# A change to a kernel

A Trainium2 kernel in Tile. Each change is traced through the code before it is run; then its result is given, and at the end why.

## The inputs

From the reference program:

~~~python
D_MODEL = 1024
BATCH = 1
SEQ = 256
DEPTH = 2
HEAD_DIM = 64
N_MIXERS = 4
GROUP_WIDTH = D_MODEL // N_MIXERS
N_HEADS = GROUP_WIDTH // HEAD_DIM
ROPE_THETA = 10000.0
EPS = 1e-6
Q_BLOCK = 128
NEG_INF = -1e30
NSA_CMP_LEN = 32
NSA_CMP_STRIDE = 16
NSA_SLC_LEN = 64
NSA_TOP_N = 16
NSA_WINDOW = 512
NSA_FORCED_LOCAL = 2
DIFF_HALF = HEAD_DIM // 2
MLSTM_CHUNK = 64
MLSTM_CONV = 4
DILATED_PATTERNS = ((128, 1), (512, 4), (2048, 16))
DILATED_PAD = 2048
D_FF = ((8 * D_MODEL + 3 * 256 - 1) // (3 * 256)) * 256
IN_SPLITS = (
    GROUP_WIDTH,
    HEAD_DIM, HEAD_DIM,
    HEAD_DIM, HEAD_DIM,
    HEAD_DIM, HEAD_DIM,
    3 * N_HEADS,
    GROUP_WIDTH, GROUP_WIDTH, GROUP_WIDTH,
    GROUP_WIDTH, GROUP_WIDTH,
    N_HEADS, N_HEADS, GROUP_WIDTH,
    GROUP_WIDTH, GROUP_WIDTH, GROUP_WIDTH,
)
D_IN = sum(IN_SPLITS)
kernel_name = 'hybrid_nsa_diff_mlstm_dilated_trunk'
_drawn_inputs = setup_inputs
def setup_inputs(seed: int = 0) -> dict:
    key = jax.random.key(seed)
    k = jax.random.split(key, 20)
    f32 = jnp.float32
    def normal(kk, shape, scale):
        return jax.random.normal(kk, shape, f32) * scale
    def gain(kk, shape):
        return 1.0 + 0.02 * jax.random.normal(kk, shape, f32)
    forget_bias = jnp.linspace(3.0, 6.0, N_HEADS, dtype=f32)
    mlstm_gate_b = jnp.stack([normal(k[10], (DEPTH, N_HEADS), 0.1),
                              forget_bias + normal(k[11], (DEPTH, N_HEADS), 0.1)], axis=1)
    return {
        'x': normal(k[0], (BATCH, SEQ, D_MODEL), 1.0),
        'norm_mix': gain(k[1], (DEPTH, D_MODEL)),
        'w_in': normal(k[2], (DEPTH, D_MODEL, D_IN), D_MODEL ** -0.5),
        'nsa_cmp_pos': normal(k[3], (DEPTH, 2, NSA_CMP_LEN, HEAD_DIM), 0.1),
        'nsa_cmp_w': normal(k[4], (DEPTH, 2, NSA_CMP_LEN * HEAD_DIM, HEAD_DIM), (NSA_CMP_LEN * HEAD_DIM) ** -0.5),
        'diff_lambda': normal(k[5], (DEPTH, 4, DIFF_HALF), 0.1),
        'diff_norm': gain(k[6], (DEPTH, HEAD_DIM)),
        'mlstm_conv_w': normal(k[7], (DEPTH, MLSTM_CONV, GROUP_WIDTH), MLSTM_CONV ** -0.5),
        'mlstm_conv_b': normal(k[8], (DEPTH, GROUP_WIDTH), 0.02),
        'mlstm_wq': normal(k[9], (DEPTH, N_HEADS, HEAD_DIM, HEAD_DIM), HEAD_DIM ** -0.5),
        'mlstm_wk': normal(k[12], (DEPTH, N_HEADS, HEAD_DIM, HEAD_DIM), HEAD_DIM ** -0.5),
        'mlstm_gate_b': mlstm_gate_b,
        'mlstm_norm': gain(k[13], (DEPTH, GROUP_WIDTH)),
        'w_out': normal(k[14], (DEPTH, D_MODEL, D_MODEL), D_MODEL ** -0.5),
        'norm_ffn': gain(k[15], (DEPTH, D_MODEL)),
        'w_gate': normal(k[16], (DEPTH, D_MODEL, D_FF), D_MODEL ** -0.5),
        'w_up': normal(k[17], (DEPTH, D_MODEL, D_FF), D_MODEL ** -0.5),
        'w_down': normal(k[18], (DEPTH, D_FF, D_MODEL), D_FF ** -0.5),
        'norm_final': gain(k[19], (D_MODEL,)),
    }
def setup_inputs(seed=0):
    import zlib
    import numpy as np
    out = dict(_drawn_inputs(seed))
    spreads = {}
    factors = {'diff_norm': 4.89,
     'mlstm_conv_b': 4.437,
     'mlstm_norm': 7.387,
     'norm_ffn': 2.781,
     'norm_final': 7.98,
     'nsa_cmp_pos': 3.115}
    for name, (base, spread) in spreads.items():
        noise = np.random.default_rng([zlib.crc32(name.encode()), seed]).standard_normal(out[name].shape)
        drawn = base * np.exp(spread * noise) if base else spread * noise
        out[name] = jnp.asarray(drawn.astype(out[name].dtype))
    for name, factor in factors.items():
        out[name] = (out[name] * factor).astype(out[name].dtype)
    return out
~~~

## The kernel

This version passes the check below. Parts that the changes do not touch are left out, as marked.

~~~python
import math
from contextlib import ExitStack
import numpy as np
import concourse.bass as bass
import concourse.tile as tile
from concourse import mybir
from concourse._compat import with_exitstack
F32 = mybir.dt.float32
F32R = mybir.dt.float32r
BF = mybir.dt.bfloat16
AF = mybir.ActivationFunctionType
OP = mybir.AluOpType
AX = mybir.AxisListType
PSUM = bass.MemoryType.PSUM
P = 128
SEQ = 256
D = 1024
NH = 4
HD = 64
KB = D // P
D_IN = 2964
D_FF = 2816
# ... lines 23 to 29 stand in the diff
            ag=(640, 12), bq=(652, 256), bk=(908, 256), bv=(1164, 256), cu=(1420, 256), cv=(1676, 256),
            ci=(1932, 4), cf=(1936, 4), co=(1940, 256), dq=(2196, 256), dk=(2452, 256), dv=(2708, 256))
_ORDER = ['aq', 'ks', 'kw', 'kc', 'vc', 'vs', 'vw', 'ag', 'ci', 'cf', 'cu', 'cv', 'co',
          'bq', 'bk', 'dq', 'dk', 'bv', 'dv']
COL = {}
_c = 0
for _n in _ORDER:
    COL[_n] = _c
    _c += _SRC[_n][1]
# ... lines 39 to 51 stand in the diff
for _n, _w in _KB.items():
    BOFF[_n] = _c
# ... lines 54 to 64 stand in the diff
    ps = ctx.enter_context(tc.tile_pool(name="ps", bufs=1, space=PSUM))
    def mmbank(name):
        return ps.tile([P, 512], F32, name=name, tag="mm", bufs=4)
    def aux(name):
        return ps.tile([P, 512], F32, name=name, tag="aux", bufs=3)
    def pvbank(name):
        return ps.tile([P, 512], F32, name=name, tag="pv", bufs=1)
    xs = const.tile([P, 2, D], F32, name="xs")
    ident = const.tile([P, P], F32, name="ident")
# ... lines 74 to 84 stand in the diff
        return kbt[:, BOFF[n]:BOFF[n] + _KB[n]]
    bigp = ctx.enter_context(tc.tile_pool(name="bigp", bufs=1))
# ... lines 87 to 103 stand in the diff
    G.memset(uT[:, :, 0:3], 0.0)
    v1c = const.tile([P, 2, NH, HD + 1], F32, name="v1c")
    v1d = const.tile([P, 2, NH, HD + 1], F32, name="v1d")
    for v in (v1c, v1d):
        G.memset(v[:, :, :, HD:HD + 1], 1.0)
# ... lines 109 to 119 stand in the diff
        nc.sync.dma_start(rw, bcast(rowp[l]))
        d['gateb'] = rw[:, 0:8]
        d['mnorm'] = rw[:, 8:264]
        d['lamv'] = rw[:, 264:392].rearrange("p (a b) -> p a b", a=4)
        d['dnorm'] = rw[:, 392:456]
        lam_init = 0.8 - 0.6 * math.exp(-0.3 * l)
        lp = par.tile([P, 2, 32], F32, name="lp")
        ls = par.tile([P, 2], F32, name="ls")
        V.tensor_tensor(out=lp, in0=d['lamv'][:, 0:4:2, :], in1=d['lamv'][:, 1:4:2, :], op=OP.mult)
        V.tensor_reduce(out=ls, in_=lp, op=OP.add, axis=AX.X)
        le = par.tile([P, 2], F32, name="le")
        S.activation(le, ls, AF.Exp)
        d['nlam'] = par.tile([P, 1], F32, name="nlam")
        V.scalar_tensor_tensor(out=d['nlam'], in0=le[:, 1:2], scalar=-lam_init, in1=le[:, 0:1],
                               op0=OP.add, op1=OP.subtract)
        d['subg'] = par.tile([P, HD], F32, name="subg")
# ... lines 136 to 151 stand in the diff
        T.matmul(acc, xh, wl, start=False, stop=False)
        T.matmul(acc, xl, wh, start=False, stop=last)
    def rstd_of(ms, shape, name):
        e = sm.tile([P] + shape, F32, name=name + "e")
        r = sm.tile([P] + shape, F32, name=name)
        n = 1
        for s in shape:
            n *= s
        G.tensor_scalar(e, ms, EPS, None, op0=OP.add)
        nh = nhalf[:, :n]
        if len(shape) == 2:
# ... lines 163 to 187 stand in the diff
        w = 2 * hd
        t2 = w512("rope2")[:, :n * w].rearrange("p (n w) -> p n w", n=n)
        eng.tensor_tensor(out=dst, in0=zsrc, in1=c[:, None, :].to_broadcast([P, n, w]), op=OP.mult)
# ... lines 191 to 196 left out
        for a, b, out in twice:
            bc = [P, b - a, 2, w]
            eng.tensor_tensor(out=out.rearrange("p (n c w) -> p n c w", c=2, w=w),
                              in0=dst[:, a:b, None, :].to_broadcast(bc), in1=t2[:, a:b, None, :].to_broadcast(bc),
# ... lines 201 to 246 stand in the diff
                T.transpose(pq[:, b * SEQ + t * P:b * SEQ + (t + 1) * P], zc('aq', t, 256)[:, b * P:(b + 1) * P], ident)
        q0 = q512("q0")
        S.activation(q0, heads(pq, 2), AF.Copy, scale=0.125)
# ... lines 250 to 254 left out
        gs = work.tile([P, 2, 12], F32, name="gs")
        S.activation(gs, z[:, :, COL['ag']:COL['ag'] + 12], AF.Tanh, scale=0.5)
        V.tensor_scalar(gs, gs, 0.5, 0.5, op0=OP.mult, op1=OP.add)
        def m4(n):
            return kc(n).rearrange("p (t n) -> p t n", t=2)
        cs = work.tile([P, 2, NH, NCMP], F32, name="cs")
# ... lines 261 to 263 left out
            V.tensor_tensor(out=cs[:, t], in0=pcv[:, t], in1=m4('cadd')[:, t, None, :].to_broadcast([P, NH, NCMP]),
                            op=OP.add)
        V.tensor_reduce(out=nm, in_=cs, op=OP.max, axis=AX.X)
        V.tensor_tensor(out=cs, in0=cs, in1=nm[:, :, :, None].to_broadcast([P, 2, NH, NCMP]), op=OP.subtract)
        S.activation(cs, cs, AF.Exp)
        for t in range(2):
            V.tensor_tensor(out=cs[:, t], in0=cs[:, t], in1=m4('c01')[:, t, None, :].to_broadcast([P, NH, NCMP]),
                            op=OP.mult)
        zz = sm.tile([P, 2, NH], F32, name="czz")
        V.tensor_reduce(out=zz, in_=cs, op=OP.add, axis=AX.X)
        V.tensor_scalar(zz, zz, 1e-30, None, op0=OP.max)
        V.reciprocal(out=zz, in_=zz)
        V.tensor_tensor(out=zz, in0=zz, in1=gs[:, :, 0:4], op=OP.mult)
        V.tensor_tensor(out=cs, in0=cs, in1=zz[:, :, :, None].to_broadcast([P, 2, NH, NCMP]), op=OP.mult)
# ... lines 278 to 289 stand in the diff
            ra = w512("ra")[:, 0:384]
            qd = w512("qd")
# ... lines 292 to 298 left out
        qs = [q512("qTa", F32R) for _ in range(2)]
        kh = q512("kTa", F32R).rearrange("p s (m k) -> p s m k", m=2)
        kl = q512("kTa", F32R)[0:64].rearrange("p s (m k) -> p s m k", m=2)
        for i in range(2):
            p3 = heads(pr[i], 2)
            S.activation(qs[i], p3, AF.Copy, scale=0.125)
            V.scalar_tensor_tensor(out=qs[i][64:P], in0=p3[64:P], scalar=0.125, in1=qs[i][64:P].bitcast(F32),
                                   op0=OP.mult, op1=OP.subtract)
# ... lines 307 to 319 stand in the diff
                        bank = aux("sa")
                    off = 0 if t else b * 256
                    sc = bank[:, off:off + 256 * ns]
                    qh = qs[h // 2][:, h % 2, t * P:(t + 1) * P]
                    T.matmul(sc, qh, kh[:, 0:ns].rearrange("p s m k -> p (s m k)"), start=True, stop=False)
# ... lines 325 to 360 stand in the diff
        V.tensor_tensor(out=gt, in0=z[:, :, ci:ci + 8], in1=d['gateb'][:, None, :].to_broadcast([P, 2, 8]), op=OP.add)
        fa = sm.tile([P, 2, NH], F32, name="fa")
        S.activation(fa, gt[:, :, 4:8], AF.Abs)
        S.activation(fa, fa, AF.Exp, scale=-1.0)
        w = sm.tile([P, 2, NH], F32, name="lw")
        V.tensor_scalar(w, fa, 2.0, None, op0=OP.add)
        V.reciprocal(out=w, in_=w)
        V.tensor_tensor(out=w, in0=w, in1=fa, op=OP.mult)
        w2 = sm.tile([P, 2, NH], F32, name="lw2")
        V.tensor_tensor(out=w2, in0=w, in1=w, op=OP.mult)
        pl = sm.tile([P, 2, NH], F32, name="lpl")
# ... lines 372 to 374 left out
        V.scalar_tensor_tensor(out=pl, in0=pl, scalar=1.0, in1=w, op0=OP.add, op1=OP.mult)
        lf = sm.tile([P, 2, NH], F32, name="lf")
        V.tensor_scalar(lf, gt[:, :, 4:8], 0.0, None, op0=OP.min)
        V.scalar_tensor_tensor(out=lf, in0=pl, scalar=-2.0, in1=lf, op0=OP.mult, op1=OP.add)
        pg = aux("gT")
        for t in range(2):
# ... lines 381 to 389 stand in the diff
        V.scalar_tensor_tensor(out=nml[:, 0:256], in0=rM, scalar=-1.0, in1=nmh[:, 0:256].bitcast(F32),
                               op0=OP.mult, op1=OP.subtract)
# ... lines 392 to 408 left out
        cw = d['conv']
# ... lines 410 to 415 left out
        S.activation(th, uc, AF.Tanh, scale=0.5)
        V.scalar_tensor_tensor(out=uc, in0=th, scalar=1.0, in1=uc, op0=OP.add, op1=OP.mult)
# ... lines 418 to 452 left out
        V.scalar_tensor_tensor(out=og, in0=og, scalar=1.0, in1=d['hgh'][:, None, :].to_broadcast([P, 2, 256]),
                               op0=OP.add, op1=OP.mult)
        for t in range(2):
# ... lines 456 to 464 left out
            p4 = heads(po[:, 0:260], 4)
# ... lines 466 to 469 left out
            hh = w256("hh")
            V.tensor_tensor(out=hh, in0=p4[:, :, 0:HD], in1=den[:, :, None].to_broadcast([P, NH, HD]), op=OP.mult)
            sq = w256("hsq")
            S.activation(sq, hh, AF.Square, scale=0.125)
            ms = sm.tile([P, NH], F32, name="hms")
# ... lines 475 to 481 stand in the diff
        pk = aux("kT" + tag)
        for t in range(2):
            rr = w512("rqk")
# ... lines 485 to 490 left out
        S.activation(qT, heads(pq, 2), AF.Copy, scale=scale)
        V.tensor_copy(kT.rearrange("p b t -> p (b t)"), pk)
        return qT, kT
    def mixer_b(l, z, d, o):
        qT, kT = qk_T(z, COL['bq'], 16, 16, 32.0 ** -0.5, "b", G)
        for t in range(2):
# ... lines 497 to 515 left out
                V.tensor_scalar(zb[:, 1], zb[:, 1], d['nlam'], None, op0=OP.mult)
# ... lines 517 to 526 left out
            po = pvbank("ob")
# ... lines 528 to 531 left out
            p4 = heads(po[:, 0:256], 4)
            sq = w256("bsq")
            S.activation(sq, p4, AF.Square, scale=0.125)
            ob = w256("ob")
            V.tensor_tensor(out=ob, in0=p4, in1=d['subg'][:, None, :].to_broadcast([P, NH, HD]), op=OP.mult)
# ... lines 537 to 543 stand in the diff
        for t in range(2):
            G.tensor_copy(v1d[:, t, :, 0:HD], heads(z[:, t, COL['dv']:COL['dv'] + 256], 4))
        for t in range(2):
            n = P * (t + 1)
            pm = heads(t4(), 4)
# ... lines 549 to 567 left out
            po = pvbank("od")
# ... lines 569 to 571 left out
            p4 = heads(po[:, 0:260], 4)
            rz = sm.tile([P, NH], F32, name="rzd")
# ... lines 574 to 595 stand in the diff
            pt = aux("oT")
            for t in range(2):
                for b in range(2):
                    T.transpose(pt[:, b * SEQ + t * P:b * SEQ + (t + 1) * P], o[:, t, b * P:(b + 1) * P], ident)
            hi, lo = oT[i] = halves("oT")
            S.activation(hi, heads(pt, 2), AF.Copy)
            V.tensor_tensor(out=lo, in0=heads(pt, 2), in1=hi.bitcast(F32), op=OP.subtract)
# ... lines 603 to 637 stand in the diff
                cs = slice(h * 512, (h + 1) * 512)
                product(acc[t][h], xh, xl, w[0][:, cs], w[1][:, cs], kk == 0, kk == nblk - 1)
            tail = nblk - 4
            for kk in range(tail):
                w = weight_unit(src[:, kk * D:(kk + 1) * D])
                for t in range(2):
                    for h in range(2):
                        step(kk, t, h, w)
            ws = [weight_unit(src[:, kk * D:(kk + 1) * D]) for kk in range(tail, nblk)]
# ... lines 647 to 659 stand in the diff
            G.tensor_scalar(rh[t], rs[t], 0.5, None, op0=OP.mult)
            G.tensor_tensor(out=r2[t], in0=rh[t], in1=rs[t], op=OP.mult)
        gT = bigp.tile([P, NFB * 2 * SEQ], F32R, name="gT", tag="big").rearrange("p (k a t) -> p k a t", a=2, k=NFB)
        off = 0
        blk = 0
        for si, (f0, fw) in enumerate(FSEG):
# ... lines 666 to 672 stand in the diff
                ga = acc[0][t][:, 0:fw]
                ua = acc[1][t] if nb == 2 else acc[0][t][:, 256:512]
# ... lines 675 to 678 left out
                pt = aux("gTp")
                for j in range(nk):
                    T.transpose(pt[:, j * P:(j + 1) * P], th[:, j * P:(j + 1) * P], ident)
                pv = pt[:, 0:fw].rearrange("p (j t) -> p j t", j=nk)
                hi, lo = (gT[:, blk:blk + nk, i, t * P:(t + 1) * P] for i in range(2))
# ... lines 684 to 709 stand in the diff
    def put(n, a):
        a = np.asarray(a, np.float32)
        kf[:a.shape[0], KOFF[n]:KOFF[n] + _KC[n]] = a.reshape(a.shape[0], -1)
# ... lines 713 to 728 left out
    b = np.zeros((P, 2))
    b[:64, 0] = 1
# ... lines 731 to 737 stand in the diff
    kb[:, BOFF['causal']:BOFF['causal'] + 256] = np.tile(tm, (1, 2))
    kb[:, BOFF['causalT']:BOFF['causalT'] + P] = tm.T
    off = np.where(mult(df.T + P) > 0, 0.0, NEG)
    kb[:, BOFF['mdil']:BOFF['mdil'] + 256] = np.concatenate([off, tm], 1)
    return np.eye(P, dtype=np.float32), kf, kb.astype(ml_dtypes.bfloat16)
def _layout(inp):
    c = np.ascontiguousarray
# ... lines 745 to 750 stand in the diff
        return c(np.concatenate([w4[..., s].reshape(L, P, -1) for s in segs], axis=-1))
    order = np.concatenate([np.arange(_SRC[n][0], _SRC[n][0] + _SRC[n][1]) for n in _ORDER])
# ... lines 753 to 761 left out
    a['w_dn'] = blocks(f['w_down'], [slice(None)])
    g = np.stack([f['norm_mix'], f['norm_ffn']], axis=1)
# ... lines 764 to 772 stand in the diff
    for i, n in enumerate(('mlstm_wq', 'mlstm_wk')):
        for h in range(NH):
            r = 64 * (h % 2)
            wqk[:, r:r + 64, i, h // 2, r:r + 64] = f[n][:, h]
    a['chan'] = c(np.concatenate([pos, conv, wqk.reshape(DEPTH, P, 512)], axis=-1))
    a['rowp'] = c(np.concatenate([f['mlstm_gate_b'].reshape(DEPTH, 8), f['mlstm_norm'],
# ... lines 779 to 785 stand in the diff
    nc = bacc.Bacc("TRN2", target_bir_lowering=False, num_devices=1)
    a = _layout(inputs)
    arrays, args = {}, []
    for n in _ARGS:
        arrays[f"in_{n}_dram"] = a[n]
        args.append(nc.dram_tensor(f"in_{n}_dram", a[n].shape, mybir.dt.from_np(a[n].dtype), kind="ExternalInput").ap())
    args.append(nc.dram_tensor("out_0_dram", (SEQ, D), F32, kind="ExternalOutput").ap())
# ... lines 793 to 796 left out
~~~

## The check

Each version is built for the chip and then run in the instruction-level simulator with its race detector on. The run must end, and the outputs must be finite and agree with the reference within bounds. A version can fail by a data race, a semaphore race, a deadlock, NaN or inf, wrong values, a read of memory that it has not written, or a refusal by the build. The simulator fills memory that was never written with NaN and refuses most reads of bytes that still belong to an earlier tile. Tile gives a tile its slot at its first write; tiles of one tag take their slots in the order in which the code first writes them, while other ready work may be reordered; a deadlock over slots is found when the kernel is built. The race detector takes semaphore waits and drains, with what follows from them, as order. Queue order serves between TensorE's matmuls and transposes, except in the row-tile case below; on another engine it does not order a compute instruction's write after an earlier compute instruction's read, whatever the distance. It also counts as data races, when nothing orders them, two engines on one PSUM bank and 32-partition quadrant, reads included; two matmuls from different row tiles of one tiling mode into one bank and quadrant; and two Pool instructions in which different Q7 cores both read or both write the same 16 partitions, the cores being counted from each operand's start partition. A wait on an engine's compute instruction covers its earlier compute instructions. Most reads of SBUF or PSUM bytes last written under another tensor's name are refused, padding included.

## Change 1, to the kernel above

~~~diff
--- before.py
+++ after.py
@@ -23,7 +23,11 @@
 NFB = D_FF // P
 DEPTH = 2
 EPS = 1e-6
-SPLIT_PRIO = 400
+WARM = 11
+NPOS = (1, 1, 0)
+QB = 7
+NS = 6
+PB = 4
 NCMP = 15
 NEG = -1e30
 _SRC = dict(aq=(0, 256), kc=(256, 64), vc=(320, 64), ks=(384, 64), vs=(448, 64), kw=(512, 64), vw=(576, 64),
@@ -39,13 +43,15 @@
 CHUNKS = [(c, min(512, D_IN - c)) for c in range(0, D_IN, 512)]
 FSEG = [(0, 256)] + [(256 + 512 * i, 512) for i in range(5)]
 GORD = [0, 2, 1, 3]
-_KC = dict(cos64=128, sin64=128, cos32=64, sin32=64, mdiag=128, moff=128, cadd=30, c01=30, bdk=2, bd60=4, sel=64)
+_KC = dict(cos64=128, sin64=128, cadd=30, c01=30, bdk=2, bd60=4, selk=30, selv=120, cos32=64, sin32=64, mdiag=128,
+           moff=128)
 KOFF = {}
 _c = 0
 for _n, _w in _KC.items():
     KOFF[_n] = _c
     _c += _w
 KCOLS = _c
+KEARLY = KOFF['cos32']
 _KB = dict(ident=128, causal=256, mdil=256, causalT=128)
 BOFF = {}
 _c = 0
@@ -54,11 +60,11 @@
     _c += _w
 BCOLS = _c
 @with_exitstack
-def trunk(ctx, tc, x, w_in, w_out, w_gu, w_dn, gains, gfin, cmpw, chan, rowp, ident_d, kf, kb, out):
+def trunk(ctx, tc, x, xt, w_in, w_out, w_gu, w_dn, gains, gfin, cmpw, chan, rowp, ident_d, kf, kb, out):
     nc = tc.nc
     V, S, G, T = nc.vector, nc.scalar, nc.gpsimd, nc.tensor
     const = ctx.enter_context(tc.tile_pool(name="const", bufs=1))
-    par = ctx.enter_context(tc.tile_pool(name="par", bufs=2))
+    par = ctx.enter_context(tc.tile_pool(name="par", bufs=1))
     wp = ctx.enter_context(tc.tile_pool(name="wp", bufs=2))
     work = ctx.enter_context(tc.tile_pool(name="work", bufs=1))
     sm = ctx.enter_context(tc.tile_pool(name="sm", bufs=2))
@@ -74,11 +80,7 @@
     kft = const.tile([P, KCOLS], F32, name="kft")
     kbt = const.tile([P, BCOLS], BF, name="kbt")
     gain = const.tile([P, DEPTH, 2, KB], F32, name="gain")
-    nc.sync.dma_start(ident, ident_d)
-    for h in range(2):
-        nc.sync.dma_start(xs[:, 0, h * 512:(h + 1) * 512], x[0:P, h * 512:(h + 1) * 512])
     S.dma_start(gain, gains)
-    S.dma_start(xs[:, 1], x[P:2 * P])
     def kc(n, rows=P):
         return kft[0:rows, KOFF[n]:KOFF[n] + _KC[n]]
     def kbc(n):
@@ -87,17 +89,24 @@
     cur = {}
     slot = [0]
     def t4():
-        i = 2 * D_IN + slot[0] % 6 * 1024
+        i = 2 * D_IN + slot[0] % NS * 1024
         slot[0] += 1
         return cur['big'][:, i:i + 1024]
     def q512(name, dt=F32):
-        return work.tile([P, 2, SEQ], dt, name=name, tag="q512", bufs=6)
+        return work.tile([P, 2, SEQ], dt, name=name, tag="q512", bufs=QB)
     def w512(name):
         return work.tile([P, 512], F32, name=name, tag="w512", bufs=4)
     def w256(name):
         return work.tile([P, NH, HD], F32, name=name, tag="w256", bufs=4)
     def halves(name):
-        return [work.tile([P, 2, SEQ], F32R, name=name + str(i), tag="aT", bufs=12) for i in range(2)]
+        return [work.tile([P, 2, SEQ], F32R, name=name + str(i), tag="oT", bufs=8) for i in range(2)]
+    wz = work.tile([P, D], BF, name="sq", bufs=1)[:, 0:512]
+    V.memset(wz, 0.0)
+    wb = aux("warm")
+    for _ in range(WARM):
+        T.matmul(wb, wz[:, 0:P], wz, start=True, stop=True)
+    tz = const.tile([P, 1], BF, name="tz")
+    S.activation(tz, wz[:, 0:1], AF.Tanh)
     nhalf = const.tile([P, 8], F32, name="nhalf")
     V.memset(nhalf, -0.5)
     uT = const.tile([P, 2, 260], F32, name="uT")
@@ -109,11 +118,14 @@
     def bcast(ap):
         return ap.partition_broadcast(P)
     pars = []
-    def load_params(l):
-        d = {}
-        ch = par.tile([P, 554], F32, name="chan")
-        nc.sync.dma_start(ch, chan[l])
-        d['posr'] = ch[:, 0:32].rearrange("p (m q c) -> p m q c", m=2, q=8)
+    def load_positions(l):
+        d = {'ch': par.tile([P, 554], F32, name="chan")}
+        nc.sync.dma_start(d['ch'][:, 0:32], chan[l, :, 0:32])
+        d['posr'] = d['ch'][:, 0:32].rearrange("p (q m c) -> p q m c", q=8, m=2)
+        return d
+    def load_params(l, d):
+        ch = d['ch']
+        nc.sync.dma_start(ch[:, 32:], chan[l, :, 32:])
         d['conv'] = ch[:, 32:42].rearrange("p (b j) -> p b j", b=2)
         d['wqk'] = ch[:, 42:554].rearrange("p (i b n) -> p i b n", i=2, b=2)
         rw = par.tile([P, 456], F32, name="rowp")
@@ -136,16 +148,24 @@
         V.tensor_scalar(d['subg'], d['dnorm'], 1.0 - lam_init, None, op0=OP.mult)
         d['hgh'] = par.tile([P, 256], F32, name="hgh")
         V.tensor_scalar(d['hgh'], d['mnorm'], 0.5, None, op0=OP.mult)
-        return d
-    def weight_unit(src):
+    def weight_unit(src, gn=None, parts=1):
         n = src.shape[-1]
         raw = wp.tile([P, 1024], F32, name="wraw", bufs=4)
         hi = wp.tile([P, 1024], F32R, name="whi", bufs=4)
         lo = wp.tile([P, 1024], F32R, name="wlo", bufs=4)
-        with tc.high_priority(offset=SPLIT_PRIO):
-            nc.sync.dma_start(raw[:, :n], src)
+        for i in range(parts):
+            c = slice(i * n // parts, (i + 1) * n // parts)
+            nc.sync.dma_start(raw[:, c], src[:, c])
+        if gn is None:
             S.activation(hi[:, :n], raw[:, :n], AF.Copy)
             V.tensor_tensor(out=lo[:, :n], in0=raw[:, :n], in1=hi[:, :n].bitcast(F32), op=OP.subtract)
+            return hi, lo
+        w = n // gn.shape[1]
+        for k in range(gn.shape[1]):
+            c = slice(k * w, (k + 1) * w)
+            S.activation(hi[:, c], raw[:, c], AF.Copy, scale=gn[:, k:k + 1])
+            V.scalar_tensor_tensor(out=lo[:, c], in0=raw[:, c], scalar=gn[:, k:k + 1], in1=hi[:, c].bitcast(F32),
+                                   op0=OP.mult, op1=OP.subtract)
         return hi, lo
     def product(acc, xh, xl, wh, wl, first, last):
         T.matmul(acc, xh, wh, start=first, stop=False)
@@ -163,25 +183,31 @@
             nh = nh.rearrange("p (a b) -> p a b", a=shape[0])
         G.tensor_tensor(out=r, in0=e, in1=nh, op=OP.pow)
         return r
-    def norm_in(gn, tag):
-        pairs = [halves("hT") for _ in range(4)]
+    def norm_tiles():
+        hs = [work.tile([P, 4, SEQ], F32R, name="hT", bufs=2) for _ in range(2)]
+        ls = [work.tile([P, 4, SEQ], F32R, name="lT", bufs=2) for _ in range(2)]
+        return hs, ls, [(hs[k // 4][:, k % 4], ls[k // 4][:, k % 4]) for k in range(KB)]
+    def norm_rstd(t, tag):
+        sq = work.tile([P, D], BF, name="sq", bufs=1)
+        ms = sm.tile([P, 1], F32, name="ms" + tag)
+        S.activation(sq, xs[:, t, :], AF.Square, scale=1.0 / 32.0, accum_out=ms)
+        return rstd_of(ms, [1], f"rstd{tag}{t}")
+    def norm_in(tag):
+        hs, ls, xT = norm_tiles()
         rs = []
-        for t in range(2):
+        def part(t):
+            tt = slice(t * P, (t + 1) * P)
             for h in range(2):
                 pt = aux("xT")
                 for j in range(4):
-                    k = 4 * h + j
-                    pj = pt[:, j * P:(j + 1) * P]
-                    T.transpose(pj, xs[:, t, k * P:(k + 1) * P], ident)
-                    hi, lo = (a[:, k % 2, t * P:(t + 1) * P] for a in pairs[k // 2])
-                    S.activation(hi, pj, AF.Copy, scale=gn[:, k:k + 1])
-                    V.scalar_tensor_tensor(out=lo, in0=pj, scalar=gn[:, k:k + 1], in1=hi.bitcast(F32), op0=OP.mult,
-                                           op1=OP.subtract)
-            sq = work.tile([P, D], BF, name="sq", bufs=1)
-            ms = sm.tile([P, 1], F32, name="ms" + tag)
-            S.activation(sq, xs[:, t, :], AF.Square, scale=1.0 / 32.0, accum_out=ms)
-            rs.append(rstd_of(ms, [1], f"rstd{tag}{t}"))
-        return pairs, rs
+                    T.transpose(pt[:, j * P:(j + 1) * P], xs[:, t, (4 * h + j) * P:(4 * h + j + 1) * P], ident)
+                p4 = heads(pt, 4)
+                last = S.activation(hs[h][:, :, tt], p4, AF.Copy)
+                V.tensor_tensor(out=ls[h][:, :, tt], in0=p4, in1=hs[h][:, :, tt].bitcast(F32), op=OP.subtract)
+            if t:
+                with tc.issue_after(last.ins):
+                    rs.extend(norm_rstd(t, tag) for t in range(2))
+        return xT, rs, part
     def rope(eng, zsrc, n, hd, t, dst, twice=()):
         c = kc('cos64' if hd == 32 else 'cos32').rearrange("p (t d) -> p t d", t=2)[:, t, :]
         s = kc('sin64' if hd == 32 else 'sin32').rearrange("p (t d) -> p t d", t=2)[:, t, :]
@@ -201,46 +227,55 @@
                               op=OP.add)
     def heads(ap, n):
         return ap.rearrange("p (n w) -> p n w", n=n)
-    def mixer_a(l, z, d, o):
+    def split(shape, src, name, tag="split"):
+        n = int(np.prod(shape[1:]))
+        w, bufs = (288, 2) if tag == "split" else (256, 4)
+        hi, lo = (work.tile([P, w], F32R, name=name, tag=tag, bufs=bufs)[0:shape[0], 0:n] for _ in range(2))
+        if len(shape) == 3:
+            hi, lo = (heads(a, shape[1]) for a in (hi, lo))
+        S.activation(hi, src, AF.Copy)
+        V.tensor_tensor(out=lo, in0=src, in1=hi.bitcast(F32), op=OP.subtract)
+        return hi, lo
+    def mixer_a(l, z, d):
         def zc(n, t, w):
             return z[:, t, COL[n]:COL[n] + w]
         pc = aux("cT")
-        for m, n in enumerate(('kc', 'vc')):
-            for t in range(2):
-                dup = w256("dup").rearrange("p a b -> p (a b)")[:, 0:P]
-                G.tensor_copy(heads(dup, 2), zc(n, t, 64)[:, None, :].to_broadcast([P, 2, 64]))
-                T.transpose(pc[:, m * 256 + t * P:m * 256 + (t + 1) * P], dup, ident)
-        ext = work.tile([P, 2, 8, 18], F32, name="ext")
-        G.tensor_copy(ext[:, :, :, 16:18], d['posr'])
-        pv5 = pc.rearrange("p (m a q r) -> p m q a r", m=2, a=16, q=8, r=2)
-        for half in range(2):
-            q = slice(64 * half, 64 * half + 64)
-            S.activation(ext[q, :, :, 0:16], pv5[q, :, :, :, half], AF.Copy)
+        for t in range(2):
+            T.transpose(pc[:, t * P:(t + 1) * P], zc('kc', t, P), ident)
+        ext = w512("ext")[:, 0:288].rearrange("p (q m n) -> p q m n", q=8, m=2)
+        V.tensor_copy(ext[:, :, :, 16:18], d['posr'])
+        pv5 = pc[:, 0:256].rearrange("p (a q r) -> p q a r", a=16, q=8, r=2)
+        for m in range(2):
+            for half in range(2):
+                dst, src = ext[64 * half:64 * half + 64, :, m, 0:16], pv5[64 * m:64 * m + 64, :, :, half]
+                if half == m:
+                    S.activation(dst, src, AF.Copy)
+                else:
+                    V.tensor_copy(dst, src)
+        eh, el = split([P, 8, 36], ext.rearrange("p q m n -> p q (m n)"), "exts")
         py = aux("yT")
-        yv = py[:, 0:36].rearrange("p (m n) -> p m n", m=2)
-        for m in range(2):
-            cw = t4().rearrange("p (q n) -> p q n", q=8)
-            G.dma_start(cw, cmpw[l, :, m])
-            for p in range(8):
-                T.matmul(yv[:, m, :], cw[:, p, :], ext[:, m, p, :], start=(p == 0), stop=(p == 7))
-        ys = work.tile([P, 2, 18], F32, name="ys")
-        S.activation(ys, yv, AF.Copy)
-        rk = work.tile([P, NCMP], F32, name="rk")
-        rv = work.tile([P, NH, NCMP], F32, name="rv")
-        for half in range(2):
-            q = slice(64 * half, 64 * half + 64)
-            V.tensor_tensor(out=rk[q], in0=ys[q, 0, half:half + 15],
-                            in1=ys[q, 0, 16 + half:17 + half].to_broadcast([64, NCMP]), op=OP.add)
-            V.tensor_tensor(out=rv[q], in0=ys[q, 1, half:half + 15][:, None, :].to_broadcast([64, NH, NCMP]),
-                            in1=ys[q, 1, 16 + half:17 + half][:, None, :].to_broadcast([64, NH, NCMP]), op=OP.add)
+        for u in range(2):
+            wh, wl = cur['cmpw'][u]
+            for i in range(4):
+                p, cs = 4 * u + i, slice(i * 256, (i + 1) * 256)
+                product(py[0:36, 0:256], eh[:, p], el[:, p], wh[:, cs], wl[:, cs], p == 0, p == 7)
+        yk = w512("yk")[0:36, 0:256].rearrange("p (a b d) -> p a b d", a=2, b=2)
+        yv = work.tile([36, 2, HD], F32, name="yv")
+        S.activation(yk, heads(py[0:36, 0:128], 2)[:, :, None, :].to_broadcast([36, 2, 2, HD]), AF.Copy)
+        V.tensor_copy(yv, heads(py[0:36, 128:256], 2))
         pk = aux("kcs")
-        T.matmul(pk[:, 0:NCMP], sel[:, 0:P], rk, start=True, stop=True)
-        T.matmul(pk[0:60, 256:512], rv.rearrange("p h n -> p (h n)"), sel, start=True, stop=True)
+        selk, selv = heads(kc('selk', 36), 2), heads(kc('selv', 36), 2)
+        for c in range(2):
+            T.matmul(pk[:, 0:NCMP], yk[:, c].rearrange("p a d -> p (a d)"), selk[:, c], start=(c == 0), stop=(c == 1))
+        for c in range(2):
+            T.matmul(pk[0:60, 256:320], selv[:, c], yv[:, c], start=(c == 0), stop=(c == 1))
         kcb = work.tile([P, 2, NCMP], F32, name="kcb")
-        V.tensor_tensor(out=kcb, in0=pk[:, None, 0:NCMP].to_broadcast([P, 2, NCMP]), in1=kc('bdk')[:, :, None].to_broadcast([P, 2, NCMP]), op=OP.mult)
-        vcb = work.tile([60, NH, HD], F32, name="vcb")
-        V.tensor_tensor(out=vcb, in0=heads(pk[0:60, 256:512], 4), in1=kc('bd60', 60)[:, :, None].to_broadcast([60, NH, HD]),
-                        op=OP.mult)
+        V.tensor_tensor(out=kcb, in0=pk[:, None, 0:NCMP].to_broadcast([P, 2, NCMP]),
+                        in1=kc('bdk')[:, :, None].to_broadcast([P, 2, NCMP]), op=OP.mult)
+        vcb = heads(w512("vcb")[0:60, 0:256], NH)
+        V.tensor_tensor(out=vcb, in0=pk[0:60, None, 256:320].to_broadcast([60, NH, HD]),
+                        in1=kc('bd60', 60)[:, :, None].to_broadcast([60, NH, HD]), op=OP.mult)
+        vcs = split([60, NH * HD], vcb.rearrange("p h d -> p (h d)"), "vcs", "w256")
         pq = aux("qT0")
         for t in range(2):
             for b in range(2):
@@ -278,12 +313,13 @@
         pct = aux("csT")
         for t in range(2):
             T.transpose(pct[0:60, t * P:(t + 1) * P], cs[:, t].rearrange("p h n -> p (h n)"), ident)
-        cT = work.tile([60, SEQ], F32, name="cT")
-        S.activation(cT, pct[0:60, 0:SEQ], AF.Copy)
+        cTs = split([60, SEQ], pct[0:60, 0:SEQ], "cT")
         pco = aux("ocmp")
-        for t in range(2):
-            T.matmul(pco[:, t * 256:(t + 1) * 256], cT[:, t * P:(t + 1) * P], vcb.rearrange("p h d -> p (h d)"), start=True, stop=True)
-        S.activation(o, heads(pco, 2), AF.Copy)
+        for b in range(2):
+            c = slice(b * P, (b + 1) * P)
+            product(pco[:, b * SEQ:(b + 1) * SEQ], vcs[0][:, c], vcs[1][:, c], *cTs, True, True)
+        oc = q512("oc")
+        S.activation(oc, heads(pco, 2), AF.Copy)
         pr = [aux("qTr") for _ in range(2)]
         pkk = aux("kTr")
         for t in range(2):
@@ -307,13 +343,25 @@
         k4 = pkk.rearrange("p (s m k) -> p s m k", s=2, m=2)
         S.activation(kh, k4, AF.Copy)
         V.tensor_tensor(out=kl, in0=k4[0:64], in1=kh[0:64].bitcast(F32), op=OP.subtract)
+        return qs, kh, kl, gs, oc
+    def mixer_a2(l, z, d):
+        qs, kh, kl, gs, oc = cur['a']
+        def zc(n, t, w):
+            return z[:, t, COL[n]:COL[n] + w]
+        zv = z[:, :, COL['vs']:COL['vs'] + P].rearrange("p s (m d) -> p s m d", m=2)
+        v4 = vz[:, :, 1:9].rearrange("p i (s m c) d -> p i s m c d", s=2, m=2)[:, :, :, :, 0]
+        S.activation(v4[:, 0], zv, AF.Copy)
+        V.tensor_tensor(out=v4[:, 1], in0=zv, in1=v4[:, 0].bitcast(F32), op=OP.subtract)
+        hi, lo = halves("oT")
+        g4 = gs[:, :, 4:12].rearrange("p t (m b r) -> p t r b m", m=2, b=2)
         for t in range(2):
             ns = t + 1
-            zs = sm.tile([P, NH, 2], F32, name="zsa")
-            nma = sm.tile([P, NH, 2], F32, name="nma")
-            po = pvbank("oa")
+            tt = slice(t * P, (t + 1) * P)
+            po = heads(pvbank("oa")[:, 0:SEQ], 2)
             for r in range(2):
                 pm = t4().rearrange("p (b m k) -> p b m k", b=2, m=2)
+                zs = sm.tile([P, 2, 2], F32, name="zsa")
+                nma = sm.tile([P, 2, 2], F32, name="nma")
                 for b in range(2):
                     h = 2 * b + r
                     if t == 1 or b == 0:
@@ -325,36 +373,35 @@
                     T.matmul(sc, qh[0:64], kl[:, 0:ns].rearrange("p s m k -> p (s m k)"), start=False, stop=False)
                     T.matmul(sc[:, 256 * t:], kbc('ident'), kbc('causal'), start=False, stop=True)
                     s4 = sc.rearrange("p (s m k) -> p m s k", s=ns, m=2)
-                    V.tensor_reduce(out=nma[:, h], in_=s4, op=OP.max, axis=AX.XY, negate=True)
+                    V.tensor_reduce(out=nma[:, b], in_=s4, op=OP.max, axis=AX.XY, negate=True)
                     for m in range(2):
                         S.activation(pm[:, b, m, 0:ns * P].rearrange("p (s k) -> p s k", s=ns), s4[:, m], AF.Exp,
-                                     bias=nma[:, h, m:m + 1], accum_out=zs[:, h, m:m + 1])
-                pT = t4().rearrange("p (b m s k) -> p b m s k", b=2, m=2, s=2)
+                                     bias=nma[:, b, m:m + 1], accum_out=zs[:, b, m:m + 1])
+                V.reciprocal(out=zs, in_=zs)
+                V.tensor_tensor(out=zs, in0=zs, in1=g4[:, t, r], op=OP.mult)
+                for b in range(2):
+                    for m in range(2):
+                        V.tensor_scalar(pm[:, b, m, 0:ns * P], pm[:, b, m, 0:ns * P], zs[:, b, m:m + 1], None,
+                                        op0=OP.mult)
                 for s in range(ns):
                     pt = aux("pTa")
                     for b in range(2):
                         for m in range(2):
                             i = 2 * b + m
                             T.transpose(pt[:, i * P:(i + 1) * P], pm[:, b, m, s * P:(s + 1) * P], ident)
-                    p5 = pt.rearrange("p (b m k) -> p b m k", b=2, m=2)
-                    if s == 0:
-                        S.activation(pT[:, :, :, s, :], p5, AF.Copy)
-                    else:
-                        V.tensor_copy(pT[:, :, :, s, :], p5)
-                for b in range(2):
-                    h = 2 * b + r
-                    for m, vn in enumerate(('vs', 'vw')):
-                        for s in range(ns):
-                            T.matmul(po[:, (h * 2 + m) * 64:(h * 2 + m + 1) * 64], pT[:, b, m, s, :], zc(vn, s, 64),
-                                     start=(s == 0), stop=(s == ns - 1))
-            V.reciprocal(out=zs, in_=zs)
-            V.tensor_tensor(out=zs, in0=zs, in1=gs[:, t, 4:12].rearrange("p (m h) -> p h m", m=2), op=OP.mult)
-            tmp = q512("tmpa").rearrange("p a (b m d) -> p (a b) m d", b=2, m=2)
-            V.tensor_tensor(out=tmp, in0=po.rearrange("p (h m d) -> p h m d", h=NH, m=2),
-                            in1=zs[:, :, :, None].to_broadcast([P, NH, 2, 64]), op=OP.mult)
-            ot = heads(o[:, t], 4)
-            G.tensor_tensor(out=ot, in0=ot, in1=tmp[:, :, 0, :], op=OP.add)
-            G.tensor_tensor(out=ot, in0=ot, in1=tmp[:, :, 1, :], op=OP.add)
+                    p4 = pt.rearrange("p (b m k) -> p b m k", b=2, m=2)
+                    ph, pl = (work.tile([P, 2, 2, P], F32R, name="pTa", bufs=PB) for _ in range(2))
+                    S.activation(ph, p4, AF.Copy)
+                    V.tensor_tensor(out=pl, in0=p4, in1=ph.bitcast(F32), op=OP.subtract)
+                    for m in range(2):
+                        c = 2 * (2 * s + m) + 1 - r
+                        vh, vl = (vz[:, i, c:c + 2].rearrange("p c d -> p (c d)") for i in range(2))
+                        product(po, vh, vl, ph[:, :, m], pl[:, :, m], r == 0 and s == 0 and m == 0,
+                                r == 1 and s == ns - 1 and m == 1)
+            V.tensor_tensor(out=oc[:, :, tt], in0=po, in1=oc[:, :, tt], op=OP.add)
+            S.activation(hi[:, :, tt], oc[:, :, tt], AF.Copy)
+            V.tensor_tensor(out=lo[:, :, tt], in0=oc[:, :, tt], in1=hi[:, :, tt].bitcast(F32), op=OP.subtract)
+        return hi, lo
     def mixer_c(l, z, d, o):
         ci = COL['ci']
         gt = sm.tile([P, 2, 8], F32, name="gt")
@@ -381,9 +428,9 @@
             T.transpose(pg[0:4, t * P:(t + 1) * P], lf[:, t, :], ident)
             T.transpose(pg[0:4, 256 + t * P:256 + (t + 1) * P], gt[:, t, 0:4], ident)
         rF, rG, rM = (w256("rows").rearrange("p a b -> p (a b)")[0:4] for _ in range(3))
-        V.tensor_tensor_scan(out=rF, data0=ones4, data1=pg[0:4, 0:256], initial=0.0, op0=OP.mult, op1=OP.add)
+        V.tensor_tensor_scan(out=rF, data0=v1c[0:4, 0, 0, HD:HD + 1].to_broadcast([4, SEQ]), data1=pg[0:4, 0:256], initial=0.0, op0=OP.mult, op1=OP.add)
         V.tensor_tensor(out=rG, in0=pg[0:4, 256:512], in1=rF, op=OP.subtract)
-        V.tensor_tensor_scan(out=rM, data0=ones4, data1=rG, initial=0.0, op0=OP.mult, op1=OP.max)
+        V.tensor_tensor_scan(out=rM, data0=v1c[0:4, 0, 0, HD:HD + 1].to_broadcast([4, SEQ]), data1=rG, initial=0.0, op0=OP.mult, op1=OP.max)
         V.tensor_tensor(out=rF, in0=rF, in1=rM, op=OP.add)
         nmh, nml = negm[0:4], negm[32:36]
         V.tensor_scalar(nmh[:, 0:256], rM, -1.0, None, op0=OP.mult)
@@ -475,7 +522,7 @@
             V.tensor_reduce(out=ms, in_=sq, op=OP.add, axis=AX.X)
             rr = rstd_of(ms, [NH], "hrs")
             G.tensor_tensor(out=hh, in0=hh, in1=heads(og[:, t], 4), op=OP.mult)
-            V.tensor_tensor(out=heads(o[:, t], 4), in0=hh, in1=rr[:, :, None].to_broadcast([P, NH, HD]),
+            G.tensor_tensor(out=heads(o[:, t], 4), in0=hh, in1=rr[:, :, None].to_broadcast([P, NH, HD]),
                             op=OP.mult)
     def qk_T(z, col, n, hd, scale, tag, eng):
         pq = aux("qT" + tag)
@@ -537,7 +584,7 @@
             ms = sm.tile([P, NH], F32, name="bms")
             V.tensor_reduce(out=ms, in_=sq, op=OP.add, axis=AX.X)
             rr = rstd_of(ms, [NH], "brs")
-            V.tensor_tensor(out=heads(o[:, t], 4), in0=ob, in1=rr[:, :, None].to_broadcast([P, NH, HD]),
+            G.tensor_tensor(out=heads(o[:, t], 4), in0=ob, in1=rr[:, :, None].to_broadcast([P, NH, HD]),
                             op=OP.mult)
     def mixer_d(l, z, d, o):
         qT, kT = qk_T(z, COL['dq'], 8, 32, 0.125, "d", G)
@@ -574,22 +621,22 @@
             V.reciprocal(out=rz, in_=p4[:, :, HD])
             V.tensor_tensor(out=heads(o[:, t], 4), in0=p4[:, :, 0:HD],
                             in1=rz[:, :, None].to_broadcast([P, NH, HD]), op=OP.mult)
+    vz = const.tile([P, 2, 9, HD], F32R, name="vz")
     selrow = const.tile([36, NH, P], F32R, name="selrow")
     negm = const.tile([36, 384], F32R, name="negm")
-    ones4 = const.tile([4, SEQ], F32, name="ones4")
-    sel = const.tile([P, 256], F32, name="sel")
     def load_consts():
-        nc.sync.dma_start(kft, kf)
-        nc.sync.dma_start(kbt, kb)
+        nc.sync.dma_start(kft[:, KEARLY:], kf[:, KEARLY:])
         for a in (selrow.rearrange("p h n -> p (h n)"), negm):
             V.tensor_scalar(a, ident[0:36, 0:1].to_broadcast([36, a.shape[1]]), 0.0, None, op0=OP.mult)
+        V.tensor_scalar(vz[:, :, 0:9:2], ident[:, 0:1].to_broadcast([P, 2, 5, HD]) , 0.0, None, op0=OP.mult)
         for r in (0, 32):
             V.tensor_copy(selrow[r:r + 4], ident[r:r + 4, r:r + 4, None].to_broadcast([4, NH, P]))
-        V.memset(ones4, 1.0)
-        V.tensor_copy(heads(sel, 4), kc('sel')[:, None, :].to_broadcast([P, NH, HD]))
+    d = None
     for l in range(DEPTH):
-        hT, rs = norm_in(gain[:, l, 0], "m")
-        cur['big'] = bigp.tile([P, 2 * D_IN + 6 * 1024], F32, name="zbig", tag="big")
+        if l == 0:
+            hs, ls, hT = norm_tiles()
+            rs = []
+        cur['big'] = bigp.tile([P, 2 * D_IN + NS * 1024], F32, name="zbig", tag="big")
         z = cur['big'][:, 0:2 * D_IN].rearrange("p (t c) -> p t c", t=2)
         oT = [None] * 4
         def finish(i, o):
@@ -603,35 +650,71 @@
         def group(i, f):
             o = work.tile([P, 2, 256], F32, name="o", bufs=2)
             f(l, z, d, o)
-            finish(i, o)
-        def columns(src, nu, w, accs, pairs, first):
+            return o
+        def first_x(u):
+            raw = w512("xT")
+            nc.sync.dma_start(raw, xt[:, u * 512:(u + 1) * 512])
+            h, lw = (a[u // 2][:, 2 * (u % 2):2 * (u % 2) + 2] for a in (hs, ls))
+            S.activation(h, heads(raw, 2), AF.Copy)
+            V.tensor_tensor(out=lw, in0=heads(raw, 2), in1=h.bitcast(F32), op=OP.subtract)
+        def columns(src, gn, w, accs, xT, first, ahead=None):
             units = []
-            for u in range(nu):
-                units.append(weight_unit(src[:, u * 2 * w:(u + 1) * 2 * w]))
-            steps = [(u, t) for u in range(nu) for t in range(2)]
+            for u in range(KB // 2):
+                if ahead:
+                    ahead(u)
+                units.append(weight_unit(src[:, u * 2 * w:(u + 1) * 2 * w], gn[:, 2 * u:2 * u + 2],
+                                         2 if ahead is first_x and u == 0 else 1))
+            steps = [(u, t) for u in range(KB // 2) for t in range(2)]
             if first:
                 steps.sort(key=lambda v: v[1])
             for u, t in steps:
                 wh, wl = units[u]
                 for k in range(2):
-                    xh, xl = (a[:, k, t * P:(t + 1) * P] for a in pairs[u])
+                    kk = 2 * u + k
+                    xh, xl = (a[:, t * P:(t + 1) * P] for a in xT[kk])
                     cs = slice(k * w, (k + 1) * w)
-                    product(accs[t], xh, xl, wh[:, cs], wl[:, cs], u == 0 and k == 0, u == nu - 1 and k == 1)
+                    product(accs[t], xh, xl, wh[:, cs], wl[:, cs], kk == 0, kk == KB - 1)
+        zacc = []
+        def to_z(c):
+            c0, w = CHUNKS[c]
+            for t in range(2):
+                S.activation(z[:, t, c0:c0 + w], zacc[c][t], AF.Copy, scale=rs[t])
+        def rest_x(u):
+            if u == 1:
+                for t in range(2):
+                    nc.sync.dma_start(xs[:, t], x[t * P:(t + 1) * P])
+                nc.sync.dma_start(ident, ident_d)
+                rs.extend(norm_rstd(t, "m") for t in range(2))
+                to_z(0)
+        def rest_par(u):
+            nonlocal d
+            if u == 0:
+                d = load_positions(0)
+                nc.sync.dma_start(kft[:, :KEARLY], kf[:, :KEARLY])
+                nc.sync.dma_start(kbt, kb)
+            if u == 3:
+                load_params(0, d)
+                load_consts()
+                cur['a'] = mixer_a(l, z, d)
         for c, (c0, w) in enumerate(CHUNKS):
-            acc = [mmbank(f"zp{t}")[:, 0:w] for t in range(2)]
-            columns(w_in[l, :, 8 * c0:8 * (c0 + w)], 4, w, acc, hT, c == 0)
-            if l == 0 and c == 0:
-                load_consts()
-                d = load_params(0)
-            for t in range(2):
-                S.activation(z[:, t, c0:c0 + w], acc[t], AF.Copy, scale=rs[t])
+            zacc.append([mmbank(f"zp{t}")[:, 0:w] for t in range(2)])
+            columns(w_in[l, :, 8 * c0:8 * (c0 + w)], gain[:, l, 0], w, zacc[c], hT, l > 0 and c == 0,
+                    None if l else {0: first_x, 1: rest_x, 2: rest_par}.get(c))
             if c == 1:
-                group(0, mixer_a)
+                cur['cmpw'] = [weight_unit(cmpw[l, :, u * 1024:(u + 1) * 1024]) for u in range(2)]
+            if l or c:
+                to_z(c)
+            if c == 1 and l:
+                cur['a'] = mixer_a(l, z, d)
             if c == 2:
-                group(1, mixer_c)
-        group(2, mixer_b)
-        group(3, mixer_d)
-        def wide(src, opair, nblk, name):
+                oc = group(1, mixer_c)
+                oT[0] = mixer_a2(l, z, d)
+        finish(1, oc)
+        ob = group(2, mixer_b)
+        od = group(3, mixer_d)
+        finish(2, ob)
+        finish(3, od)
+        def wide(src, opair, nblk, name, part):
             acc = [[mmbank(f"{name}{t}{h}") for h in range(2)] for t in range(2)]
             def step(kk, t, h, w):
                 xh, xl = (a[:, t * P:(t + 1) * P] for a in opair(kk))
@@ -647,13 +730,21 @@
             for t in range(2):
                 for h in range(2):
                     for kk in range(tail, nblk):
+                        if part and (t, h, kk - tail) == NPOS:
+                            part(0)
                         step(kk, t, h, ws[kk - tail])
                     xx = xs[:, t, h * 512:(h + 1) * 512]
                     V.tensor_tensor(out=xx, in0=acc[t][h], in1=xx, op=OP.add)
-        wide(w_out[l], lambda kk: [a[:, kk % 2] for a in oT[kk // 2]], KB, "op")
-        hT, rs = norm_in(gain[:, l, 1], "f")
+            if part:
+                part(1)
+        hT, rs, part = norm_in("f")
+        wide(w_out[l], lambda kk: [a[:, kk % 2] for a in oT[kk // 2]], KB, "op", part)
         if l + 1 < DEPTH:
-            d = load_params(l + 1)
+            d = load_positions(l + 1)
+            load_params(l + 1, d)
+        else:
+            gf = work.tile([P, D], F32, name="gfin", tag="hT", bufs=2)
+            nc.sync.dma_start(gf, bcast(gfin[0]))
         rh = [sm.tile([P, 1], F32, name=f"rh{t}") for t in range(2)]
         r2 = [sm.tile([P, 1], F32, name=f"r2{t}") for t in range(2)]
         for t in range(2):
@@ -666,7 +757,7 @@
             nb = 2 if fw == 512 else 1
             acc = [[mmbank(f"f{i}{t}") for t in range(2)] for i in range(nb)]
             for i in range(nb):
-                columns(w_gu[l, :, off:off + 4096], 4, 512, acc[i], hT, si == 0)
+                columns(w_gu[l, :, off:off + 4096], gain[:, l, 1], 512, acc[i], hT, si == 0)
                 off += 4096
             nk = fw // P
             for t in range(2):
@@ -684,26 +775,28 @@
                 S.activation(hi, pv, AF.Copy)
                 V.tensor_tensor(out=lo, in0=pv, in1=hi.bitcast(F32), op=OP.subtract)
             blk += nk
-        if l + 1 == DEPTH:
-            gf = par.tile([P, D], F32, name="gfin", bufs=1)
-            nc.sync.dma_start(gf, bcast(gfin[0]))
-        wide(w_dn[l], lambda kk: [gT[:, kk, i] for i in range(2)], NFB, "dn")
-    yy = bigp.tile([P, 2, D], F32, name="yy", tag="big")
+        part = None
+        if l + 1 < DEPTH:
+            hT, rs, part = norm_in("m")
+        wide(w_dn[l], lambda kk: [gT[:, kk, i] for i in range(2)], NFB, "dn", part)
     for t in range(2):
         ms = sm.tile([P, 2], F32, name="msfin")
+        ys = []
         for h in range(2):
             hs = slice(h * 512, (h + 1) * 512)
             sq = work.tile([P, D], BF, name="sq", bufs=1)[:, hs]
             S.activation(sq, xs[:, t, hs], AF.Square, scale=1.0 / 32.0, accum_out=ms[:, h:h + 1])
-            (G if h == 0 else V).tensor_tensor(out=yy[:, t, hs], in0=xs[:, t, hs], in1=gf[:, hs], op=OP.mult)
+            ys.append(w512("y"))
+            if h == 0:
+                G.tensor_tensor(out=ys[h], in0=xs[:, t, hs], in1=gf[:, hs], op=OP.mult)
         e = sm.tile([P, 1], F32, name="efin")
         V.scalar_tensor_tensor(out=e, in0=ms[:, 0:1], scalar=EPS, in1=ms[:, 1:2], op0=OP.add, op1=OP.add)
         r = sm.tile([P, 1], F32, name="rfin")
         G.tensor_tensor(out=r, in0=e, in1=nhalf[:, 0:1], op=OP.pow)
-        S.activation(yy[:, t, 0:512], yy[:, t, 0:512], AF.Copy, scale=r)
-        V.tensor_scalar(yy[:, t, 512:D], yy[:, t, 512:D], r, None, op0=OP.mult)
+        S.activation(ys[0], ys[0], AF.Copy, scale=r)
+        V.scalar_tensor_tensor(out=ys[1], in0=xs[:, t, hs], scalar=r, in1=gf[:, hs], op0=OP.mult, op1=OP.mult)
         for h, q in ((0, S), (1, nc.sync)):
-            q.dma_start(out[t * P:(t + 1) * P, h * 512:(h + 1) * 512], yy[:, t, h * 512:(h + 1) * 512])
+            q.dma_start(out[t * P:(t + 1) * P, h * 512:(h + 1) * 512], ys[h])
 def _consts():
     import ml_dtypes
     kf = np.zeros((P, KCOLS), np.float32)
@@ -731,7 +824,12 @@
     b[64:, 1] = 1
     put('bdk', b)
     put('bd60', np.repeat(np.eye(4), NCMP, axis=0))
-    put('sel', np.tile(np.eye(64), (2, 1)))
+    for m, n in enumerate(('selk', 'selv')):
+        e = np.zeros((36, 2, NCMP))
+        for c in range(2):
+            e[18 * m + np.arange(NCMP) + c, c, np.arange(NCMP)] = 1
+            e[18 * m + 16 + c, c] = 1
+        put(n, np.tile(e[:, :, None], (1, 1, NH if m else 1, 1)))
     kb = np.zeros((P, BCOLS), np.float32)
     kb[:, BOFF['ident']:BOFF['ident'] + P] = np.eye(P)
     tm = np.where(df.T >= 0, 0.0, NEG)
@@ -745,6 +843,7 @@
     f = {k: np.asarray(v) for k, v in inp.items()}
     a = {}
     a['x'] = c(f['x'].reshape(SEQ, D))
+    a['xt'] = c(a['x'].reshape(SEQ, KB, P).transpose(2, 1, 0).reshape(P, KB * SEQ))
     def blocks(w, segs):
         L, r, _ = w.shape
         w4 = w.reshape(L, r // P, P, -1).transpose(0, 2, 1, 3)
@@ -764,9 +863,9 @@
     a['gains'] = c(g.reshape(DEPTH, 2, KB, P).transpose(3, 0, 1, 2))
     a['gfin'] = c(f['norm_final'].reshape(1, D))
     w = f['nsa_cmp_w'].reshape(DEPTH, 2, 2, 8, 2, HD, HD)
-    a['cmpw'] = c(w.transpose(0, 4, 5, 1, 3, 2, 6).reshape(DEPTH, P, 2, 8, P))
+    a['cmpw'] = c(w.transpose(0, 4, 5, 3, 1, 2, 6).reshape(DEPTH, P, 2048))
     w = f['nsa_cmp_pos'].reshape(DEPTH, 2, 2, 8, 2, HD)
-    pos = w.transpose(0, 4, 5, 1, 3, 2).reshape(DEPTH, P, 32)
+    pos = w.transpose(0, 4, 5, 3, 1, 2).reshape(DEPTH, P, 32)
     cw = np.concatenate([f['mlstm_conv_w'], f['mlstm_conv_b'][:, None]], axis=1)
     conv = cw.reshape(DEPTH, 5, 2, P).transpose(0, 3, 2, 1).reshape(DEPTH, P, 10)
     wqk = np.zeros((DEPTH, P, 2, 2, P), f['mlstm_wq'].dtype)
@@ -779,7 +878,7 @@
                                   f['diff_lambda'].reshape(DEPTH, 128), f['diff_norm']], axis=-1))
     a['ident'], a['kf'], a['kb'] = _consts()
     return a
-_ARGS = ['x', 'w_in', 'w_out', 'w_gu', 'w_dn', 'gains', 'gfin', 'cmpw', 'chan', 'rowp', 'ident', 'kf', 'kb']
+_ARGS = ['x', 'xt', 'w_in', 'w_out', 'w_gu', 'w_dn', 'gains', 'gfin', 'cmpw', 'chan', 'rowp', 'ident', 'kf', 'kb']
 def kernel(**inputs):
     import concourse.bacc as bacc
     from concourse.bass_utils import run_bass_kernel_spmd
~~~

### Trace

1. Hunks in order.
- Constants: `SPLIT_PRIO` goes. `WARM`, `NPOS`, `QB=7`, `NS=6`, `PB=4` and `KEARLY` come. `_KC` is reordered with `selk`, `selv`.
- `trunk` gains `xt`; `par` drops to one buffer; the early `ident` and `xs` loads go.
- Tags: `q512` 7, `oT` 8, `hT` and `lT` 2 each, `split` 2, `pTa` 4. Warm matmuls write an aux bank.
- Parameters load in two parts. `weight_unit` applies the gain.
- `norm_in` returns a callable `part`. `mixer_a` is rewritten and split in two, with `vz` added.
- `ones4` becomes a broadcast of `v1c`. Two products move to G.
- The main loop gets `first_x`, `rest_x`, `rest_par`, delayed finishes, and norm parts inside `wide`.
- `yy` is replaced by `w512` tiles. Host layouts change.

2. Warm-up. `V.memset(wz, 0.0)` fills 512 bf16 columns, which the matmuls and the Tanh read. The aux bank is never read. The next `sq` tile waits for release of the only slot. This closes.

3. First columns, layer 0. For u=0, `raw` gets `xt[:, 0:512]`, which is blocks 0 and 1 by 256 tokens, and lands in `hs[0][:, 0:2]`. For u=3, `hs[1][:, 2:4]` gets blocks 6 and 7. `norm_tiles` indexes `hs[k // 4][:, k % 4]`, and the host transpose (2,1,0) gives partition, block, token, so they agree. The gain multiplies weight rows: `gn[:, k:k + 1]` with `w = n // 2` matches `cs` in `columns`; for the last chunk, n=808 and w=404.

4. Is `rs` filled before `to_z`? At c=0 the call is skipped by `if l or c`. At c=1, u=1 `rest_x` loads `xs`, extends `rs`, then calls `to_z(0)`. Chunks 0 and 1 hold the four `mm` banks, and chunk 2 waits for those reads, which need only `xs` and `rs`. No cycle.

5. Weight slots. `cmpw` takes two of four `whi` slots, and chunk 2 units 0 and 1 take the others. Unit 2 needs a release. In layer 0 the reader of `cmpw` comes at `u == 3`, traced after unit 2's write. `mixer_a` needs z chunks 0 and 1, `ident`, `posr` and early `kft`, and no `wp` tile beyond `cmpw`. Ready work may be scheduled ahead of the blocked write, so it frees the slots.

6. Compression by numbers. Columns `kc` and `vc` are adjacent, so one transpose puts k on partitions 0-63 and v on 64-127. Token index is a*16+q*2+r. `ext` is 8*2*18=288 wide; columns 0:16 come from four copies and 16:18 from `posr`. The copies cross partitions by 64, a legal quadrant start, and each has one input. Row 18m+n of `py` comes from a [P,36] stationary operand, with columns (m, half, d) matching host transpose (0,4,5,3,1,2,6). `selk` row n+c, column n, plus row 16+c, reproduces `ys[half+n]+ys[16+half]`. `selv` uses 18+n+c and repeats over four heads, 2*60=120. The two groups in `pk` follow each other, so the second start clears only the bits of finished sums.

7. `ocmp`: stationary `vcs` [60,128] and moving `cTs` [60,256] give rows r*64+d for h=2b+r. The mask `bd60` limits rows (h n). Each half closes before the next start, and the output is already transposed as `oT` needs.

8. `vz`. Zeros go to positions 0,2,4,6,8; `1:9` with c=0 gives 1,3,5,7. For r=0, s=m=0, c=1: value then zero, filling partitions 0-63. For r=1, c=0: zero then value, filling 64-127. The last, s=1, m=1, r=0, is c=7, reading 7 and 8, within nine. `po` starts once (`r == 0 and s == 0 and m == 0`) and stops at r=1, s=ns-1, m=1. Every matmul covers all 128 output partitions and 256 columns. `g4` uses (m b r), the old (m h) with h=2b+r, and is multiplied into `pm` before transposing. Every `vz` position is written before it is read.

9. Does `ident[:, 0:1].to_broadcast([P, 2, 5, HD])` build? The source has two dimensions and the target four, while other calls add dimensions with `None`. The Trainium skill does not say, and the printed code holds no line that refuses it. It stays a risk.

10. Space in bytes per partition. Const: 8192+512+3424+1536+128+64+2080+4160+4608+2048+1536=28288. Par: 5696. wp: 49152. big: 12072*4=48288. Work printed: 14336+8192+4096+16384+16384+2048+2304+8192+4096, plus about 1250 small, is 77280. The sum is 208704. The `sm` tiles, mostly 64 each per pair, add near 2800, giving about 211500 against about 208 KiB. It fits narrowly; tiles in left-out lines of `mixer_c` could matter and cannot be counted.

11. `q512` across `mixer_c`. `oc`, two `qs`, `kh` and `kl` stay live until `mixer_a2`, five of seven. `mixer_c` has two left. Its allocations are in left-out lines. A need for a third at once could lock against the single `pv` slot, which `mixer_a2` first writes later. The printed lines do not show such a need.

12. Other tags. `oT`: four pairs, eight slots. `o`: `finish(1, oc)` precedes `ob`, so `ob` and `od` use two. `gf` shares `hT` while both slots hold the FFN inputs, so its write waits until the columns end. No later `hT` tile exists and the weight loads do not depend on it. `par` with one buffer: layer 1 parameters are written after the layer 0 mixers' readers, and Tile orders this.

13. Norm inside `wide`. At `(1, 1, 0)` the adds for t=0 are traced, so `part(0)` reads finished `xs[:, 0]`; `part(1)` follows all adds. `rs` is filled there, before `rs[t]` is used. The transposes use aux banks, leaving the open `mm` groups alone. `rest_par` declares `nonlocal d`, and `d = None` exists.

14. The scan reads `v1c[0:4, 0, 0, HD:HD + 1]`, set to 1.0 by G at the start; only 0:HD would be refilled. The two G products read SBUF tiles (`hh`, `ob`, `rr`) and start at partition 0, so the Q7 cores keep their own partitions. At the end, `hs` after the loop is 512:1024, right for `ys[1]`; four `w512` slots suffice.

15. Weighing. No fault follows from the printed lines. The riskiest new access is the paired read `vz[:, i, c:c + 2]`, closed by the zero write over `0:9:2` together with `v4`. What remains is the four-dimensional broadcast, the narrow space, and `q512` pressure in `mixer_c`. The forecast is a pass.

Verdict before the run: it passes the check (chance of passing: 73 in 100).

### Result

The version passed the check.

## Why change 1 passed

A near version deadlocked:

~~~text
DeadlockException: Deadlock detected!
Tile cT_467 (needed by I-469, InstActivation from kernel.py::236) is waiting for a slot of tag 'split' of pool 'work' (bufs=2); all of that tag's slots are held by vcs_430, vcs_431.
Tile chan_1692 (needed by I-1693, InstDMACopy from kernel.py::124) is waiting for a slot of tag 'chan' (without tag= or offset=, a tile's tag is its name) of pool 'par' (bufs=1); all of that tag's slots are held by chan_330.
Tile subg_1705 (needed by I-1706, InstTensorScalarPtr from kernel.py::149) is waiting for a slot of tag 'subg' (without tag= or offset=, a tile's tag is its name) of pool 'par' (bufs=1); all of that tag's slots are held by subg_369.
[cut]
~~~

From that version to this one (the hunks that bear on the fault; 3 others are left out):

~~~diff
--- before.py
+++ after.py
@@ -229,7 +228,8 @@
     def heads(ap, n):
         return ap.rearrange("p (n w) -> p n w", n=n)
-    def split(shape, src, name):
+    def split(shape, src, name, tag="split"):
         n = int(np.prod(shape[1:]))
-        hi, lo = (work.tile([P, 288], F32R, name=name, tag="split", bufs=XB)[0:shape[0], 0:n] for _ in range(2))
+        w, bufs = (288, 2) if tag == "split" else (256, 4)
+        hi, lo = (work.tile([P, w], F32R, name=name, tag=tag, bufs=bufs)[0:shape[0], 0:n] for _ in range(2))
         if len(shape) == 3:
             hi, lo = (heads(a, shape[1]) for a in (hi, lo))
@@ -273,8 +273,8 @@
         V.tensor_tensor(out=kcb, in0=pk[:, None, 0:NCMP].to_broadcast([P, 2, NCMP]),
                         in1=kc('bdk')[:, :, None].to_broadcast([P, 2, NCMP]), op=OP.mult)
-        vcb = work.tile([60, NH, HD], F32, name="vcb")
+        vcb = heads(w512("vcb")[0:60, 0:256], NH)
         V.tensor_tensor(out=vcb, in0=pk[0:60, None, 256:320].to_broadcast([60, NH, HD]),
                         in1=kc('bd60', 60)[:, :, None].to_broadcast([60, NH, HD]), op=OP.mult)
-        vcs = split([60, NH * HD], vcb.rearrange("p h d -> p (h d)"), "vcs")
+        vcs = split([60, NH * HD], vcb.rearrange("p h d -> p (h d)"), "vcs", "w256")
         pq = aux("qT0")
         for t in range(2):
~~~

The easiest place to break was the overlap of two of the pairs made by `split` in `mixer_a`. `vcs` is made early and last read by `product(pco[...], vcs[0][:, c], vcs[1][:, c], *cTs, True, True)`. The same products read `cTs`, so both pairs, four tiles, must be live together.

The near version put both pairs under tag `split` with two slots. Its message shows `cT_467` waiting while `vcs_430` and `vcs_431` hold both. Those can be released only after products that need `cT`: a cycle inside the program. The rule is in the message and in Tile's slot sharing by tag. The waits of `chan_1692` and `subg_1705` on one-buffer `par` tiles are likely consequences, since layer 0 never finishes.

The passing version calls `split(..., "vcs", "w256")`, and `w, bufs = (288, 2) if tag == "split" else (256, 4)` gives that tag four slots. `vcs` takes two of them, at 256 columns, which fits `NH * HD` = 256. `cT` then has tag `split` to itself. The earlier `exts` pair in that tag is last read by the `py` products, which need no `cT`, so both its slots come free. The printed part of `mixer_a` puts nothing else in `w256`. No program came from the near version, so nothing of it reaches a chip.

The trace in hindsight. No single step decided it. The deciding slots were not traced: step 7 follows `vcs` and `cTs` as operands only, and step 12, on tags, counts neither `split` nor `w256`. The outcome was reached without closing the main risk.

Step 6 is false in "The copies cross partitions by 64": of the four, only the two with `half != m` do; the other two stay on their partitions. The byte sums of step 10 recount to 28288, 5696 and 208704.

The result settles for the build the broadcast doubt of step 9, the space doubt of step 10 and the `q512` doubt of step 11. Steps 10 and 11 rested partly on left-out lines, and step 9 stayed a guess.

To carry over. When a helper allocates pairs under a shared tag, list each pair's last reader and check that no such reader also needs a later tile of the same tag beyond its `bufs`.
